# A change to a kernel

A Trainium2 kernel in Tile. Each change is traced through the code before it is run; then its result is given, and at the end why.

## The inputs

From the reference program:

~~~python
D_MODEL = 1024
BATCH = 1
SEQ = 256
DEPTH = 2
DEC_BATCH = 1
DEC_SEQ = 1024
PAST_LEN = 512
GRID_W = 64
D_MIX = 2 * D_MODEL
A_INNER = D_MIX // 2
A_HEAD_DIM = 64
A_HEADS = A_INNER // A_HEAD_DIM
A_GROUPS = 4
A_HPG = A_HEADS // A_GROUPS
A_D_STATE = 128
A_GN = A_GROUPS * A_D_STATE
A_CONV = 4
A_CONV_CH = A_INNER + 2 * A_GN
A_CHUNK = 128
A_IN = A_INNER + A_CONV_CH + 2 * A_HEADS
B_CH = D_MIX // 2
B_CONV = 31
B_IN = 3 * B_CH
L0_IN = A_IN + B_IN
L0_OUT = A_INNER + B_CH
C_WIDTH = D_MIX
C_GROUPS = 16
C_GROUP_DIM = C_WIDTH // C_GROUPS
C_CHUNK = 128
L1_IN = 3 * C_WIDTH
ALPHA = (2 * DEPTH) ** 0.25
BETA = (8 * DEPTH) ** -0.25
LN_EPS = 1e-5
RMS_EPS = 1e-5
POS_BASE = 10000.0
kernel_name = "hybrid_ssd_conformer_gmlp_diffusion_step"
_first_inputs = setup_inputs
_narrow_inputs = setup_inputs
~~~

The reference program's inputs, by name, type and shape:

~~~text
x_prompt: float32 [1, 256, 1024]
x_sample: float32 [1, 1024, 1024]
state_ssd_fwd_l0: float32 [1, 16, 64, 128]
state_ssd_bwd_l0: float32 [1, 16, 64, 128]
c: float32 [1, 1024]
c_ctx: float32 [1024]
ada_w_l0: float32 [1024, 3072]
ada_b_l0: float32 [3072]
w_in_l0: float32 [1024, 6176]
a_conv_w_l0: float32 [4, 2048]
a_conv_b_l0: float32 [2048]
a_dt_bias_f_l0: float32 [16]
a_dt_bias_b_l0: float32 [16]
a_log_f_l0: float32 [16]
a_log_b_l0: float32 [16]
a_d_l0: float32 [16]
a_norm_w_l0: float32 [1024]
b_conv_w_l0: float32 [31, 1024]
b_conv_b_l0: float32 [1024]
b_ln_g_l0: float32 [1024]
b_ln_b_l0: float32 [1024]
w_out_l0: float32 [2048, 1024]
ln_g_l0: float32 [1024]
ln_b_l0: float32 [1024]
ada_w_l1: float32 [1024, 3072]
ada_b_l1: float32 [3072]
w_in_l1: float32 [1024, 6144]
c_ln_g_l1: float32 [2048]
c_ln_b_l1: float32 [2048]
c_ws_l1: float32 [16, 128, 128]
c_bs_l1: float32 [16, 128]
w_out_l1: float32 [2048, 1024]
ln_g_l1: float32 [1024]
ln_b_l1: float32 [1024]
~~~

## The kernel

This version passes the check below. Parts that the changes do not touch are left out, as marked.

~~~python
from contextlib import ExitStack
import concourse.bass as bass
import concourse.tile as tile
from concourse import mybir
F32 = mybir.dt.float32
F32R = mybir.dt.float32r
AF = mybir.ActivationFunctionType
ALU = mybir.AluOpType
MULT, ADD, SUB, MAX, MIN, POW = ALU.mult, ALU.add, ALU.subtract, ALU.max, ALU.min, ALU.pow
# ... lines 10 to 19 stand in the diff
    _o += _w
NCOLS = _o
NROWS = 80
class Steps:
# ... lines 24 to 40 left out
    def flush(self):
        while self.q:
            self.q.pop()[1]()
def build(tc, I, O):
    nc = tc.nc
    V, S, G, PE, SP = nc.vector, nc.scalar, nc.gpsimd, nc.tensor, nc.sync
    with ExitStack() as ctx:
        sb = ctx.enter_context(tc.tile_pool(name="sb", bufs=1))
        pp = ctx.enter_context(tc.tile_pool(name="pp", bufs=1, space=bass.MemoryType.PSUM))
        dr = ctx.enter_context(tc.tile_pool(name="dr", bufs=1, space=bass.MemoryType.DRAM))
        Rh = sb.tile([128, NT, 8, 128], F32R, name="Rh")
# ... lines 52 to 58 stand in the diff
        def dram(name, shape):
            return O[name] if name in O else dr.tile(shape, F32, name=name)
        zD = dram("zD", [NT, 128, 1024])
# ... lines 62 to 68 left out
        grD = dram("grD", [2, 2, 1024])
# ... lines 70 to 72 left out
        fo = [0]
        def falloc(n, at=None):
            if at is not None:
                return F[:, at:at + n]
            a = F[:, fo[0]:fo[0] + n]
            fo[0] += n
            assert fo[0] <= NF, fo[0]
            return a
        cols = falloc(NCOLS)
        def col(name, a=0, b=None):
            o, w = COLS[name]
            return cols[:, o + a:o + (a + 1 if b is None else b)]
        ident = col("ident", 0, 128)
        trif = col("trif", 0, 128)
        trib = col("trib", 0, 128)
        ones = col("ones", 0, 128)
        rows = falloc(NROWS)
        sc = falloc(16)
        mod0 = falloc(48)
        mod1 = falloc(48)
# ... lines 93 to 107 stand in the diff
        def tch(ap):
            return ap.rearrange("p (t c) -> p t c", c=128)
        def bc(ap, n):
            return ap.rearrange("p (a o) -> p a o", o=1).to_broadcast([ap.shape[0], ap.shape[1], n])
        def bcm(ap, n):
            return ap.rearrange("p (o a) -> p o a", o=1).to_broadcast([ap.shape[0], n, ap.shape[1]])
        def mm(out, a, b, st, sp):
            PE.matmul(out=out, lhsT=a, rhs=b, start=st, stop=sp)
# ... lines 116 to 126 left out
        pieces = []
        def ring3(i):
            return Wr[:, i % 3, :], Wr[:, 3 + i % 3, :]
        class WStream:
# ... lines 131 to 134 left out
            def load(self):
# ... lines 136 to 138 left out
                src, n, _ = pieces[i]
                SP.dma_start(out=raw[i % 2][:, 0:n], in_=src)
                self.loaded += 1
            def need(self, i):
                while self.split_n <= i and self.split_n < len(pieces):
                    j = self.split_n
                    while self.loaded <= j:
                        self.load()
                    src, n, slot = pieces[j]
                    h, l = slot()
                    r = raw[j % 2][:, 0:n]
                    S.activation(out=h[:, 0:n], in_=r, func=AF.Copy)
                    e = V if self.eng == "v" else G
                    e.tensor_tensor(out=l[:, 0:n], in0=r, in1=h[:, 0:n].bitcast(F32), op=SUB)
                    pieces[j] = (src, n, (h, l))
                    self.split_n += 1
                    while self.loaded < self.split_n + 2 and self.loaded < len(pieces):
                        self.load()
            def get(self, i):
                self.need(i)
                return pieces[i][2]
        W = WStream()
        def add_piece(src, n, slot):
            pieces.append((src, n, slot))
            return len(pieces) - 1
        SUBS = [(0, 2), (2, 4), (6, 4)]
        def cm_sub(bank, wp, s):
# ... lines 166 to 168 left out
            for k in range(8):
# ... lines 170 to 172 left out
                mm(out, a, rl, False, False)
                mm(out, b, rh, False, k == 7)
        def tm_tile(out, wps, t, w):
            for k in range(8):
                h, l = wps[k // 4]
                q = k % 4
                a, b = h[:, q * w:(q + 1) * w], l[:, q * w:(q + 1) * w]
                rh, rl = Rh[:, t, k, :], Rl[:, t, k, :]
                mm(out, rh, a, k == 0, False)
# ... lines 182 to 191 stand in the diff
                cm_sub(b, wp, s)
                evac(s, b)
                sd.tick(T256 if s == 0 else T512)
        def split_r(t, src, eng):
            rh = Rh[:, t].rearrange("p k c -> p (k c)")
            rl = Rl[:, t].rearrange("p k c -> p (k c)")
            S.activation(out=rh, in_=src, func=AF.Copy)
            eng.tensor_tensor(out=rl, in0=src, in1=rh.bitcast(F32), op=SUB)
        def transposes(dst, srcs):
            for i, s in enumerate(srcs):
                PE.transpose(dst[:, i * 128:(i + 1) * 128], s, ident)
        with tc.manual_schedule():
            X0 = sb.tile([128, XW], F32, tag="X", name="X0")
            def xa(o, n):
                return X0[:, o:o + n]
            SP.dma_start(out=cols, in_=I["cols"])
# ... lines 208 to 284 stand in the diff
            u2 = xa(0, 1326)
            us = [cin[0], cin[1], u2]
# ... lines 287 to 293 stand in the diff
                G.memset(u[:, 0:15], 0.0)
                G.memset(u[:, 271:286], 0.0)
                G.memset(u[:, 1310:1325], 0.0)
            USEG = [(15, 256), (286, 512), (798, 512)]
            def conv31_steps(m):
                u, aD, aP = us[m % 3], accD[m % 2], accP[m % 2]
                wc = lambda k: col("cw31", m * 31 + k)
                n = 1295
                nd = 31 - POOL_TAPS
                st = []
# ... lines 304 to 312 left out
                def fin():
                    V.tensor_tensor(out=aD[:, 0:n], in0=aD[:, 0:n], in1=aP[:, 0:n], op=ADD)
                    SP.dma_start(out=cD[m, :, 0:256], in_=aD[:, 0:256])
                    SP.dma_start(out=cD[m, :, 256:1280], in_=aD[:, 271:1295])
                pi = 0
                for k in range(nd):
                    st.append((1.0, d0 if k == 0 else (lambda k=k: dk(k))))
                    while pi < POOL_TAPS and (pi + 1) * nd <= (k + 1) * POOL_TAPS:
                        st.append((0.0, (lambda k=nd + pi, f=(pi == 0): pk(k, f))))
# ... lines 322 to 365 stand in the diff
                ta, tb = sum(w for w, _ in a) or 1, sum(w for w, _ in b) or 1
                out, ia, ib, ca, cb = [], 0, 0, 0.0, 0.0
                while ia < len(a) or ib < len(b):
                    if ib >= len(b) or (ia < len(a) and ca / ta <= cb / tb):
                        out.append(a[ia]); ca += a[ia][0]; ia += 1
# ... lines 371 to 383 stand in the diff
                    n = SUBS[s][1] * 128
                    S.activation(out=sig[s], in_=b[:, 0:n], func=AF.Sigmoid)
                def e_val(s, b):
                    o, n = USEG[s]
                    V.tensor_tensor(out=u[:, o:o + n], in0=b[:, 0:n], in1=sig[s], op=MULT)
                def e_gate(s, b):
                    n = SUBS[s][1] * 128
                    t = sgt[(m * 3 + s) % 3]
                    S.activation(out=t[:, 0:n], in_=b[:, 0:n], func=AF.Silu)
# ... lines 393 to 398 stand in the diff
            lxn = [xa(4096 + i * 1024, 1024) for i in range(2)]
            lmb = [xa(6144 + i * 1024, 1024) for i in range(2)]
            def ln_stats(banks):
# ... lines 402 to 411 left out
            def lnb_steps():
                st = []
                tmp = {}
                def ld(t):
                    SP.dma_start(out=lct[t % 2].rearrange("p (m c) -> p m c", c=128),
                                 in_=cD[:, :, t * 128:(t + 1) * 128].rearrange("m p c -> p m c"))
                    SP.dma_start(out=lsg[t % 2].rearrange("p (m c) -> p m c", c=128),
                                 in_=sgD[:, :, t * 128:(t + 1) * 128].rearrange("m p c -> p m c"))
                def a(t):
# ... lines 421 to 424 left out
                    bk = [sd_bank(), sd_bank()]
# ... lines 426 to 430 left out
                def b(t):
                    x = lxn[t % 2]
                    bk = [sd_bank(), sd_bank()]
# ... lines 434 to 436 left out
                    for m in range(8):
                        S.activation(out=o[:, m * 128:(m + 1) * 128], in_=bk[m // 4][:, (m % 4) * 128:(m % 4 + 1) * 128],
                                     func=AF.Silu, scale=col("blng", m), bias=col("blnb", m))
                    G.tensor_tensor(out=o, in0=o, in1=lsg[t % 2], op=MULT)
                    SP.dma_start(out=mBD[t], in_=o)
                    if t + 2 < NT:
                        ld(t + 2)
                for t in range(NT + 1):
                    if t < NT:
                        st.append((1.0, (lambda t=t: a(t))))
                    if t >= 1:
# ... lines 448 to 454 stand in the diff
            yt = [falloc(256) for _ in range(2)]
            dtr = falloc(80)
            dtw = [zsil[1][:, 0:80], zsil[1][:, 80:160]]
            assert fo[0] <= NF
# ... lines 459 to 469 stand in the diff
                dt, Ac, eA, wd, dec = dts[g % 2]
                x = dtr
                n, r = dtw
                V.tensor_scalar(out=n, in0=x, scalar1=-1.0, scalar2=None, op0=MULT)
                V.tensor_tensor(out=n, in0=n, in1=x, op=MIN)
                S.activation(out=n, in_=n, func=AF.Exp)
# ... lines 476 to 487 left out
                for d in range(2):
                    V.tensor_tensor(out=dA[:, d * 40:(d + 1) * 40].rearrange("p (c h) -> p c h", h=4),
                                    in0=dt[:, d * 40:(d + 1) * 40].rearrange("p (c h) -> p c h", h=4),
                                    in1=bcm(arow[:, d * 16 + 4 * g:d * 16 + 4 * g + 4], NT), op=MULT)
            def dt_chain2(g):
                dt, Ac, eA, wd, dec = dts[g % 2]
                dA = dtw[0]
                bk = sd_bank()
                mm(bk[:, 0:40], trif, dA[:, 0:40], True, True)
                mm(bk[:, 40:80], trib, dA[:, 40:80], True, True)
                mm(bk[:, 80:160], ones, dA, True, True)
# ... lines 499 to 515 stand in the diff
                    return slice(d * 40 + c * 4, d * 40 + c * 4 + 4)
                def h4(ap):
                    return ap.rearrange("p (h d) -> p h d", d=64)
                def tk(c):
                    return tok[:, c * 512:(c + 1) * 512]
                def prep(c):
                    o = coff(c)
                    bk = sd_bank()
                    transposes(bk, [x0[:, o:o + 128], x1[:, o:o + 128], Bm[:, o:o + 128]])
# ... lines 525 to 553 stand in the diff
                        SP.dma_start(out=a[:, d * 512:(d + 1) * 512],
# ... lines 555 to 622 stand in the diff
                        ab_load(c + 2)
                def scc(c):
                    y = yt[c % 2]
                    bk = sd_bank()
                    transposes(bk, [y[:, 0:128], y[:, 128:256]])
# ... lines 628 to 646 stand in the diff
                zp, b4 = wG[g]
                sd.begin(pend, 78.0 if g else 26.0)
                pend = []
                W.eng = "v"
                W.need(zp[1])
                W.need(zp[1] + 1)
                wps = [W.get(zp[0]), W.get(zp[1])]
                for t in range(NT):
# ... lines 655 to 662 stand in the diff
                    sd.tick(T256)
                dt_chain(g)
# ... lines 665 to 667 left out
                for j in range(4):
# ... lines 669 to 677 left out
                    def e_c(s, b, ib=ib):
                        o, n = [(2, 256), (260, 512), (772, 512)][s]
                        S.activation(out=ib[:, o:o + n], in_=b[:, 0:n], func=AF.Copy)
                    cm_block(b4[j], e_c)
                    w4 = lambda k: col("cw4", ch * 4 + k)
                    V.tensor_scalar(out=ob, in0=ib[:, 0:1282], scalar1=w4(0), scalar2=None, op0=MULT)
                    for k in (1, 2, 3):
                        V.scalar_tensor_tensor(out=ob, in0=ib[:, k:k + 1282], scalar=w4(k), in1=ob, op0=MULT, op1=ADD)
# ... lines 686 to 691 stand in the diff
                def ld(t):
                    SP.dma_start(out=rawt[t % 2], in_=mix[t])
                ld(0)
                ld(1)
                done = [0]
                def sp(t):
                    while done[0] <= t and done[0] < NT:
# ... lines 699 to 746 left out
            def out_second(mix, wl, ysrc, pre, fin, rawt, yrt, eng):
                sd.begin([], 1.0)
                def ld(t):
                    SP.dma_start(out=rawt[t % 2], in_=mix[t])
# ... lines 751 to 766 left out
                for t in range(NT):
                    sp(t + 1)
                    bk = [mm_bank(), mm_bank()]
# ... lines 770 to 799 left out
            def fin0(t, bk, y):
# ... lines 801 to 810 left out
                def late():
                    b2 = [sd_bank(), sd_bank()]
                    for h in range(2):
                        transposes(b2[h], [o[:, (4 * h + i) * 128:(4 * h + i + 1) * 128] for i in range(4)])
                    for k in range(8):
                        src = b2[k // 4][:, (k % 4) * 128:(k % 4 + 1) * 128]
                        dst = y[:, k * 128:(k + 1) * 128]
                        if k % 2:
                            S.activation(out=dst, in_=src, func=AF.Identity, scale=A1[:, 2 * k + r:2 * k + r + 1],
                                         bias=B1[:, 2 * k + r:2 * k + r + 1])
# ... lines 821 to 884 left out
            def mixg(g, s):
                t0, nt = SUBS[s]
                bk = sd_bank()
# ... lines 888 to 892 left out
            def norm_steps(g):
                st = []
# ... lines 895 to 903 left out
            for g in range(16):
                if 1 <= g < 15:
                    vload(g + 1)
                st = []
                if g < 15:
                    st = norm_steps(g + 1) + [(4.0, (lambda s=s: mixg(g + 1, s))) for s in range(3)]
                sd.begin(st, 26.0)
                s_ = st_[g % 2]
                def e_u(s, b):
# ... lines 913 to 920 left out
                    sl_ = s_[:, t0 * 128:(t0 + nt) * 128]
# ... lines 922 to 977 left out
def _layout(inp):
    import numpy as np
    f = lambda n: np.asarray(inp[n])
    A = {}
# ... lines 982 to 987 left out
    def cmb(w, s):
        return w[:, s:s + 128].reshape(8, 128, 128).transpose(1, 0, 2).reshape(128, 1024)
    def tmp2(w, idx):
        b = w[:, idx].reshape(2, 4, 128, len(idx)).transpose(0, 2, 1, 3)
        return b.reshape(2, 128, 4 * len(idx))
    w = f("w_in_l0")
    A["wB"] = np.stack([np.stack([cmb(w, o + 128 * m) for o in (4128, 3104, 5152)]) for m in range(8)])
    A["wA"] = np.stack([np.stack([cmb(w, 1024 + 256 * g), cmb(w, 1152 + 256 * g), cmb(w, 2048 + 128 * g), cmb(w, 2560 + 128 * g)])
                        for g in range(4)])
    A["wz"] = np.stack([tmp2(w, np.concatenate([np.arange(256 * g, 256 * g + 256), 3072 + 4 * g + np.arange(4),
# ... lines 998 to 1004 stand in the diff
    w1 = f("w_in_l1")
    A["wv"] = np.stack([tmp2(w1, 2048 + np.arange(256 * nb, 256 * nb + 256)) for nb in range(8)])
    A["wug"] = np.stack([np.stack([cmb(w1, 128 * g), cmb(w1, 4096 + 128 * g)]) for g in range(16)])
    A["cws"] = f("c_ws_l1").transpose(0, 2, 1)
    A["cbs"] = f("c_bs_l1").reshape(-1)
    A["clng"] = f("c_ln_g_l1")
    A["clnb"] = f("c_ln_b_l1")
    for n, k in (("lng0r", "ln_g_l0"), ("lnb0r", "ln_b_l0"), ("lng1r", "ln_g_l1"), ("lnb1r", "ln_b_l1")):
        A[n] = f(k)
    A["stf"] = f("state_ssd_fwd_l0")[0].reshape(1024, 128).T
    A["stb"] = f("state_ssd_bwd_l0")[0].reshape(1024, 128).T
    cond = np.stack([f("c_ctx"), f("c")[0]], 0)
    i = np.arange(128)
    parts = {
        "ident": np.eye(128, dtype=np.float32),
# ... lines 1020 to 1025 stand in the diff
        "cb4": pcol(f("a_conv_b_l0")), "normw": pcol(f("a_norm_w_l0")),
        "cw31": f("b_conv_w_l0").T.reshape(8, 128, 31).transpose(1, 0, 2).reshape(128, 248),
        "cb31": pcol(f("b_conv_b_l0")), "blng": pcol(f("b_ln_g_l0")), "blnb": pcol(f("b_ln_b_l0")),
        "lng0": pcol(f("ln_g_l0")), "lnb0": pcol(f("ln_b_l0")),
# ... lines 1030 to 1036 stand in the diff
    c = np.arange(64, dtype=np.float32)[:, None] * fr
    er = np.concatenate([np.sin(r), np.cos(r)], -1)
    ec = np.concatenate([np.sin(c), np.cos(c)], -1)
    A["posr_t"], A["posc_t"] = er, ec
    A["posr_c"] = er.T.reshape(4, 128, 16).transpose(1, 0, 2).reshape(128, 64)
    A["posc_c"] = ec.T.reshape(4, 128, 64).transpose(1, 0, 2).reshape(128, 256)
    return {k: np.ascontiguousarray(v) for k, v in A.items()}
_OUTS = {"yp": (256, 1024), "ys": (1024, 1024), "hf": (128, 1024), "hb": (128, 1024)}
def kernel(**inputs):
# ... lines 1046 to 1048 left out
    A = _layout(inputs)
    nc = bacc.Bacc("TRN2", target_bir_lowering=False, num_devices=1)
    I = {k: nc.dram_tensor("in_" + k, v.shape, mybir.dt.from_np(v.dtype), kind="ExternalInput").ap() for k, v in A.items()}
    O = {k: nc.dram_tensor("out_" + k, s, F32, kind="ExternalOutput").ap() for k, s in _OUTS.items()}
# ... lines 1053 to 1060 left out
~~~

## The check

Each version is built for the chip and then run in the instruction-level simulator with its race detector on. The run must end, and the outputs must be finite and agree with the reference within bounds. A version can fail by a data race, a semaphore race, a deadlock, NaN or inf, wrong values, a read of memory that it has not written, or a refusal by the build. The simulator fills memory that was never written with NaN and refuses most reads of bytes that still belong to an earlier tile. Tile gives a tile its slot at its first write; tiles of one tag take their slots in the order in which the code first writes them, while other ready work may be reordered; a deadlock over slots is found when the kernel is built.

## Change 1, to the kernel above

~~~diff
--- before.py
+++ after.py
@@ -10,10 +10,10 @@
 ALPHA = 4.0 ** 0.25
 EPS = 1e-5
 NT = 10
-POOL_TAPS = 8
+POOL_TAPS = 7
 COLS = {}
 _o = 0
-for _n, _w in [("ident", 128), ("trif", 128), ("trib", 128), ("ones", 128), ("cond", 16),
+for _n, _w in [("ident", 128), ("trif", 128), ("trib", 128), ("ones", 128), ("cond", 16), ("sel", 2),
                ("adab0", 24), ("adab1", 24), ("cw4", 64), ("cb4", 16), ("normw", 8),
                ("cw31", 248), ("cb31", 8), ("blng", 8), ("blnb", 8), ("lng0", 8), ("lnb0", 8)]:
     COLS[_n] = (_o, _w)
@@ -52,7 +52,8 @@
         Rl = sb.tile([128, NT, 8, 128], F32R, name="Rl")
         WS = 1056
         Wr = sb.tile([128, 6, WS], F32R, name="Wr")
-        NF = 16128
+        C4 = sb.tile([128, 8, 4], F32R, name="C4")
+        NF = 16096
         F = sb.tile([128, NF], F32, name="F")
         XW = 10240
         PS = [pp.tile([128, 512], F32, name=f"ps{i}") for i in range(8)]
@@ -93,15 +94,17 @@
         A1 = falloc(16)
         B1 = falloc(16)
         arow = falloc(32)
+        normh = falloc(8)
         mhalf = falloc(16)
         dts = [[falloc(80) for _ in range(5)] for _ in range(2)]
         raw = [falloc(WS) for _ in range(2)]
         FB = fo[0]
         mmi = [0]
+        nmm = [3]
         sdi = [0]
         def mm_bank():
             mmi[0] += 1
-            return PS[(mmi[0] - 1) % 4]
+            return PS[(mmi[0] - 1) % nmm[0]]
         def sd_bank():
             sdi[0] += 1
             return PS[4 + (sdi[0] - 1) % 4]
@@ -182,10 +185,10 @@
                 mm(out, rh, b, False, False)
                 mm(out, rl, a, False, k == 7)
         sd = Steps()
+        ada_at = {}
         T256, T512 = 2.6, 5.2
         def cm_block(pi, evac):
-            W.get(pi)
-            W.need(pi + 1)
+            W.need(pi + (2 if pi in ada_at else 1))
             wp = W.get(pi)
             for s in range(3):
                 b = mm_bank()
@@ -208,77 +211,109 @@
             S.dma_start(out=rows, in_=I["rows"].partition_broadcast(128))
             posr = falloc(64)
             posc = falloc(256)
+            V.memset(mhalf, -0.5)
+            V.tensor_scalar(out=normh, in0=col("normw", 0, 8), scalar1=0.5, scalar2=None, op0=MULT)
+            S.activation(out=arow, in_=rows[:, 32:64], func=AF.Exp)
+            V.tensor_scalar(out=arow, in0=arow, scalar1=-1.0, scalar2=None, op0=MULT)
+            S.activation(out=sc, in_=col("cond", 0, 16), func=AF.Silu)
+            sc2 = sc.rearrange("p (k r) -> p k r", r=2)
+            S.activation(out=C4[:, :, 0:2], in_=sc2, func=AF.Copy)
+            V.tensor_tensor(out=C4[:, :, 2:4], in0=sc2, in1=C4[:, :, 0:2].bitcast(F32), op=SUB)
             S.dma_start(out=posr, in_=I["posr_c"])
             S.dma_start(out=posc, in_=I["posc_c"])
-            gb = falloc(1024)
-            S.dma_start(out=gb[0:2], in_=I["adab_g"][0].partition_broadcast(2))
-            V.memset(mhalf, -0.5)
-            S.activation(out=sc, in_=col("cond", 0, 16), func=AF.Silu)
-            S.activation(out=arow, in_=rows[:, 32:64], func=AF.Exp)
-            V.tensor_scalar(out=arow, in0=arow, scalar1=-1.0, scalar2=None, op0=MULT)
-            gates = falloc(1024)
-            def ada_cols(layer, ct, rawt, bank):
-                for k in range(8):
-                    mm(bank[:, 2 * ct:2 * ct + 2], rawt[:, k * 128:(k + 1) * 128], sc[:, 2 * k:2 * k + 2], k == 0, k == 7)
-            def ada_gate(layer, ct, rawt, bank):
-                for k in range(8):
-                    mm(bank[0:2, (ct % 4) * 128:(ct % 4) * 128 + 128], sc[:, 2 * k:2 * k + 2], rawt[:, k * 128:(k + 1) * 128], k == 0, k == 7)
-            adaraw = [xa(i * 1024, 1024) for i in range(10)]
-            order = []
+            def ada_piece(pi, q, bank):
+                h, l = W.get(pi)
+                for kk in range(2):
+                    k = 2 * q + kk
+                    mm(bank[0:4, :], C4[:, k, :], h[:, kk * 512:(kk + 1) * 512], k == 0, False)
+                    mm(bank[0:4, :], C4[:, k, :], l[:, kk * 512:(kk + 1) * 512], False, k == 7)
+            def ada_rows(rowt, bank, layer, j):
+                SP.dma_start(out=rowt[4:5, :], in_=I["adab"][layer:layer + 1, j * 512:(j + 1) * 512])
+                V.tensor_copy(rowt[0:4, :], bank[0:4, :])
+            def ada_cols(rowt, bank, mod, j):
+                for c in range(4):
+                    mm(bank[:, 2 * c:2 * c + 2], rowt[0:5, c * 128:(c + 1) * 128], col("sel", 0, 2)[0:5], True, True)
+                V.tensor_copy(mod[:, 8 * j:8 * j + 8], bank[:, 0:8])
+            def ada_gate(rowt, bank, layer, j):
+                mm(bank[0:2, :], col("sel", 0, 2)[0:5], rowt[0:5, :], True, True)
+                V.tensor_copy(rowt[0:2, :], bank[0:2, :])
+                SP.dma_start(out=grD[layer, :, (j - 4) * 512:(j - 3) * 512], in_=rowt[0:2, :])
+            aord = (0, 2, 1, 3)
+            wa0 = {j: [add_piece(I["ada0"][j, q], 1024, (lambda i=len(pieces): ring3(i))) for q in range(4)] for j in aord}
+            W.need(0)
+            xb = [falloc(1280) for _ in range(4)] + [xa(i * 1280, 1280) for i in range(4)]
+            tf = [falloc(1280) for _ in range(2)]
+            ar = [xa(5120 + i * 512, 512) for i in range(2)]
             for k in range(8):
-                order += [k, 8 + k]
-            order += list(range(16, 24))
-            xb = [falloc(1280) for _ in range(4)]
-            tf = [falloc(1280) for _ in range(2)]
-            li = [0]
-            def ada_load0(n):
-                while li[0] < min(n, 24):
-                    i = li[0]
-                    SP.dma_start(out=adaraw[i % 10], in_=I["ada0"][order[i]])
-                    li[0] += 1
-            for k in range(4):
                 S.dma_start(out=xb[k], in_=I["xT"][k])
-            ada_load0(10)
-            abank = PS[0]
-            mod0v = mod0.rearrange("p (c r) -> p c r", r=2)
-            for k in range(8):
-                for ct in (k, 8 + k):
-                    i = order.index(ct)
-                    ada_cols(0, ct, adaraw[i % 10], PS[k % 4])
-                    ada_load0(i + 11)
-                    V.tensor_tensor(out=mod0v[:, ct, :], in0=PS[k % 4][:, 2 * ct:2 * ct + 2],
-                                    in1=col("adab0", ct).to_broadcast([128, 2]), op=ADD)
-                V.tensor_scalar(out=mod0v[:, 8 + k, :], in0=mod0v[:, 8 + k, :], scalar1=1.0, scalar2=None, op0=ADD)
-                x = xb[k % 4]
-                xl = x[:, 256:1280].rearrange("p (r c) -> p r c", c=64)
+                xl = xb[k][:, 256:1280].rearrange("p (r c) -> p r c", c=64)
                 if k < 4:
                     pe_ = bc(posr[:, k * 16:(k + 1) * 16], 64)
                 else:
                     pe_ = bcm(posc[:, (k - 4) * 64:(k - 3) * 64], 16)
                 G.tensor_tensor(out=xl, in0=xl, in1=pe_, op=ADD)
-                t = tf[k % 2]
-                for r, (a, b) in enumerate(((0, 256), (256, 1280))):
-                    V.tensor_scalar(out=t[:, a:b], in0=x[:, a:b], scalar1=mod0v[:, 8 + k, r:r + 1],
-                                    scalar2=mod0v[:, k, r:r + 1], op0=MULT, op1=ADD)
-                if k + 4 < 8:
-                    S.dma_start(out=xb[k % 4], in_=I["xT"][k + 4])
-                S.activation(out=Rh[:, :, k, :], in_=tch(t), func=AF.Copy)
-                V.tensor_tensor(out=Rl[:, :, k, :], in0=tch(t), in1=Rh[:, :, k, :].bitcast(F32), op=SUB)
-            for ct in range(16, 24):
-                i = order.index(ct)
-                ada_gate(0, ct - 16, adaraw[i % 10], PS[4 + (ct - 16) // 4])
-            for h in range(2):
-                V.tensor_tensor(out=gates[0:2, h * 512:(h + 1) * 512], in0=PS[4 + h][0:2, :],
-                                in1=gb[0:2, h * 512:(h + 1) * 512], op=ADD)
-            S.dma_start(out=grD[0], in_=gates[0:2])
+            for n, j in enumerate(aord):
+                bank = PS[n % 2]
+                for q in range(4):
+                    W.need(wa0[j][q] + 1)
+                    ada_piece(wa0[j][q], q, bank)
+                ada_rows(ar[n % 2], bank, 0, j)
+                ada_cols(ar[n % 2], PS[2], mod0, j)
+                if j < 2:
+                    continue
+                sl_ = mod0[:, 8 * j:8 * j + 8]
+                V.tensor_scalar(out=sl_, in0=sl_, scalar1=1.0, scalar2=None, op0=ADD)
+                for k in range((j - 2) * 4, (j - 2) * 4 + 4):
+                    x, t = xb[k], tf[k % 2]
+                    for r, (a, b) in enumerate(((0, 256), (256, 1280))):
+                        V.tensor_scalar(out=t[:, a:b], in0=x[:, a:b], scalar1=mod0[:, 16 + 2 * k + r:17 + 2 * k + r],
+                                        scalar2=mod0[:, 2 * k + r:2 * k + r + 1], op0=MULT, op1=ADD)
+                    S.activation(out=Rh[:, :, k, :], in_=tch(t), func=AF.Copy)
+                    V.tensor_tensor(out=Rl[:, :, k, :], in0=tch(t), in1=Rh[:, :, k, :].bitcast(F32), op=SUB)
             fo[0] = FB
-            wB = [[add_piece(I["wB"][m, j], 1024, (lambda i=len(pieces): ring3(i))) for j in range(3)] for m in range(8)]
+            def add3(src, n=1024):
+                i = len(pieces)
+                return add_piece(src, n, lambda: ring3(i))
+            adaq = [(0, j, q) for j in (4, 5) for q in range(4)] + [(1, j, q) for j in range(6) for q in range(4)]
+            adaq.reverse()
+            def add_cm(src, with_ada):
+                i = add3(src)
+                if with_ada and adaq:
+                    l, j, q = adaq.pop()
+                    ada_at[i] = (l, j, q)
+                    add3(I[f"ada{l}"][j, q])
+                return i
+            wB = [[add_cm(I["wB"][m, j], 3 * m + j >= 8) for j in range(3)] for m in range(8)]
             wG = []
             for g in range(4):
-                z = [add_piece(I["wz"][g, q], 1056, (lambda i=len(pieces): ring3(i))) for q in range(2)]
-                b4 = [add_piece(I["wA"][g, j], 1024, (lambda i=len(pieces): ring3(i))) for j in range(4)]
+                z = [add3(I["wz"][g, q], 1056) for q in range(2)]
+                b4 = [add_cm(I["wA"][g, j], True) for j in range(4)]
                 wG.append((z, b4))
-            wOB = [[add_piece(I["wout0"][1, nb, q], 1024, (lambda i=len(pieces): ring3(i))) for q in range(2)] for nb in range(4)]
+            wOB = [[add3(I["wout0"][1, nb, q]) for q in range(2)] for nb in range(4)]
+            assert not adaq
+            zsil = [falloc(256) for _ in range(2)]
+            rowt = F[:, fo[0] - 512:fo[0]]
+            def ada_next(i):
+                if i not in ada_at:
+                    return
+                l, j, q = ada_at[i]
+                bank = PS[3]
+                ada_piece(i + 1, q, bank)
+                if q < 3:
+                    return
+                ada_rows(rowt, bank, l, j)
+                if j >= 4:
+                    ada_gate(rowt, bank, l, j)
+                    return
+                ada_cols(rowt, bank, mod1, j)
+                if j == 3:
+                    m1 = mod1.rearrange("p (c r) -> p c r", r=2)
+                    a1 = A1.rearrange("p (c r) -> p c r", r=2)
+                    b1 = B1.rearrange("p (c r) -> p c r", r=2)
+                    V.tensor_scalar(out=a1, in0=m1[:, 8:16, :], scalar1=1.0, scalar2=None, op0=ADD)
+                    V.tensor_tensor(out=b1, in0=a1, in1=bc(col("lnb0", 0, 8), 2), op=MULT)
+                    V.tensor_tensor(out=b1, in0=b1, in1=m1[:, 0:8, :], op=ADD)
+                    V.tensor_tensor(out=a1, in0=a1, in1=bc(col("lng0", 0, 8), 2), op=MULT)
             cin = [falloc(1326) for _ in range(2)]
             cm = [falloc(1282) for _ in range(4)]
             cmflat = F[:, fo[0] - 4 * 1282:fo[0]]
@@ -287,7 +322,6 @@
             accD = [xa(1326, 1296), xa(2622, 1296)]
             accP = [xa(3918, 1296), xa(5214, 1296)]
             tmpP = xa(6510, 1296)
-            ada1raw = [xa(7806 + i * 1024, 1024) for i in range(2)]
             sig = [cmflat[:, 0:256], cmflat[:, 256:768], cmflat[:, 768:1280]]
             sgt = [cmflat[:, 1280 + i * 512:1280 + (i + 1) * 512] for i in range(3)]
             for u in us:
@@ -322,44 +356,6 @@
                         pi += 1
                 st.append((1.0, fin))
                 return st
-            def ada1_steps():
-                st = []
-                def ld(i):
-                    SP.dma_start(out=ada1raw[i % 2], in_=I["ada1"][i])
-                def cs(ct):
-                    b = PS[4]
-                    ada_cols(1, ct, ada1raw[ct % 2], b)
-                    if ct + 2 < 24:
-                        ld(ct + 2)
-                def gt(ct):
-                    ada_gate(1, ct - 16, ada1raw[ct % 2], PS[5 + (ct - 16) // 4])
-                    if ct + 2 < 24:
-                        ld(ct + 2)
-                def first():
-                    ld(0)
-                    ld(1)
-                def fin():
-                    m1 = mod1.rearrange("p (c r) -> p c r", r=2)
-                    V.tensor_tensor(out=m1[:, 0:16, :], in0=PS[4][:, 0:32].rearrange("p (c r) -> p c r", r=2),
-                                    in1=bc(col("adab1", 0, 16), 2), op=ADD)
-                    a1 = A1.rearrange("p (c r) -> p c r", r=2)
-                    b1 = B1.rearrange("p (c r) -> p c r", r=2)
-                    V.tensor_scalar(out=a1, in0=m1[:, 8:16, :], scalar1=1.0, scalar2=None, op0=ADD)
-                    V.tensor_tensor(out=b1, in0=a1, in1=bc(col("lnb0", 0, 8), 2), op=MULT)
-                    V.tensor_tensor(out=b1, in0=b1, in1=m1[:, 0:8, :], op=ADD)
-                    V.tensor_tensor(out=a1, in0=a1, in1=bc(col("lng0", 0, 8), 2), op=MULT)
-                    gs = cmflat[:, 2816:3840]
-                    gbt = cmflat[:, 3840:4864]
-                    SP.dma_start(out=gbt[0:2], in_=I["adab_g"][1].partition_broadcast(2))
-                    for h in range(2):
-                        V.tensor_tensor(out=gs[0:2, h * 512:(h + 1) * 512], in0=PS[5 + h][0:2, :],
-                                        in1=gbt[0:2, h * 512:(h + 1) * 512], op=ADD)
-                    SP.dma_start(out=grD[1], in_=gs[0:2])
-                st.append((1.0, first))
-                for ct in range(24):
-                    st.append((1.0, (lambda ct=ct: (cs if ct < 16 else gt)(ct))))
-                st.append((1.0, fin))
-                return st
             def merge(a, b):
                 if not b:
                     return a
@@ -371,13 +367,9 @@
                     else:
                         out.append(b[ib]); cb += b[ib][0]; ib += 1
                 return out
-            ada1 = ada1_steps()
+            W.eng = "g"
             for m in range(8):
                 st = conv31_steps(m - 1) if m else []
-                if 1 <= m <= 6:
-                    k = (len(ada1) + 6 - m) // (7 - m)
-                    st = merge(st, ada1[:k])
-                    ada1 = ada1[k:]
                 sd.begin(st, 39.0)
                 u = us[m % 3]
                 def e_glu(s, b):
@@ -393,6 +385,7 @@
                     S.dma_start(out=sgD[m, :, SUBS[s][0] * 128:SUBS[s][0] * 128 + n], in_=t[:, 0:n])
                 for j, e in enumerate((e_glu, e_val, e_gate)):
                     cm_block(wB[m][j], e)
+                    ada_next(wB[m][j])
             pend = conv31_steps(7)
             lct = [xa(i * 1024, 1024) for i in range(2)]
             lsg = [xa(2048 + i * 1024, 1024) for i in range(2)]
@@ -448,7 +441,6 @@
                         st.append((1.0, (lambda t=t - 1: b(t))))
                 return st
             lnb = lnb_steps()
-            zsil = [falloc(256) for _ in range(2)]
             zst = [falloc(256) for _ in range(2)]
             mst = [falloc(256)]
             AB = [falloc(1024) for _ in range(2)]
@@ -459,11 +451,9 @@
             tok = xa(0, 5120)
             Hb = xa(5120, 2560)
             Hf = [xa(7680 + i * 256, 256) for i in range(2)]
-            Mt = xa(8192, 256)
-            cbfb = xa(8448, 256)
-            X2 = [xa(8704 + i * 256, 256) for i in range(2)]
-            tt = xa(9216, 512)
-            hm = [xa(9728 + i * 256, 256) for i in range(2)]
+            cbd = xa(8192, 1024)
+            cbfb = xa(9216, 256)
+            X2 = [xa(9472 + i * 256, 256) for i in range(3)]
             def coff(c):
                 return c * 128 if c < 2 else 258 + (c - 2) * 128
             def dt_chain(g):
@@ -499,17 +489,17 @@
                 b2 = sd_bank()
                 mm(b2[0:40, 0:128], dA[:, 0:40], trif, True, True)
                 mm(b2[0:40, 128:256], dA[:, 40:80], trib, True, True)
-                V.tensor_copy(Ac, bk[:, 0:80])
+                V.tensor_scalar(out=Ac, in0=bk[:, 0:80], scalar1=-1.0, scalar2=None, op0=MULT)
                 ro = zsil[0]
                 V.tensor_copy(ro[0:40, :], b2[0:40, 0:256])
                 SP.dma_start(out=abD[g].rearrange("d p i -> p d i"), in_=ro[0:40, :].rearrange("p (d i) -> p d i", i=128))
                 S.activation(out=eA, in_=bk[:, 0:80], func=AF.Exp)
                 S.activation(out=dec, in_=bk[:, 80:160], func=AF.Exp)
-                V.tensor_tensor(out=wd, in0=bk[:, 80:160], in1=Ac, op=SUB)
+                V.tensor_tensor(out=wd, in0=bk[:, 80:160], in1=Ac, op=ADD)
                 S.activation(out=wd, in_=wd, func=AF.Exp)
                 V.tensor_tensor(out=wd, in0=wd, in1=dt, op=MULT)
             def ssd_steps(g, cms):
-                dt, Ac, eA, wd, dec = dts[g % 2]
+                dt, nA, eA, wd, dec = dts[g % 2]
                 x0, x1, Bm, Cm = cms
                 st = []
                 def sl(d, c):
@@ -525,29 +515,32 @@
                     mm(bk[:, 384:512], Bm[:, o:o + 128], Cm[:, o:o + 128], True, True)
                     S.activation(out=tk(c), in_=bk[:, :], func=AF.Copy)
                 def xw(c, d):
-                    G.tensor_tensor(out=h4(X2[c % 2]), in0=h4(tk(c)[:, 0:256]), in1=bc(wd[:, sl(d, c)], 64), op=MULT)
+                    G.tensor_tensor(out=h4(X2[c % 3]), in0=h4(tk(c)[:, 0:256]), in1=bc(wd[:, sl(d, c)], 64), op=MULT)
                 def hbv(c):
                     return Hb[:, c * 256:(c + 1) * 256]
-                def p1(c):
-                    if c == 9:
+                def upd(out, h, c, d, s_):
+                    for i in range(4):
+                        q = slice(i * 64, (i + 1) * 64)
+                        V.scalar_tensor_tensor(out=out[:, q], in0=h[:, q], scalar=dec[:, sl(d, c)][:, i:i + 1], in1=s_[:, q],
+                                               op0=MULT, op1=ADD)
+                border = [9, 8, 7, 6, 5, 4, 3, 1, 0]
+                def p1(n):
+                    c = border[n]
+                    if n == 0:
                         SP.dma_start(out=hbv(9), in_=I["stb"][:, g * 256:(g + 1) * 256])
-                        xw(9, 1)
-                    if c == 2:
-                        xw(1, 1)
-                        return
+                        SP.dma_start(out=Hf[0], in_=I["stf"][:, g * 256:(g + 1) * 256])
+                        xw(border[0], 1)
+                        xw(border[1], 1)
                     bk = sd_bank()
-                    mm(bk[:, 0:256], tk(c)[:, 256:384], X2[c % 2], True, True)
-                    nxt = {3: None, 1: 0, 0: None}.get(c, c - 1)
-                    if nxt is not None:
-                        xw(nxt, 1)
+                    mm(bk[:, 0:256], tk(c)[:, 256:384], X2[c % 3], True, True)
+                    if n + 2 < 9:
+                        xw(border[n + 2], 1)
                     if c == 1:
                         V.tensor_copy(hbv(0), bk[:, 0:256])
                         return
-                    o = hm[0] if c == 0 else hbv(c - 1)
-                    G.tensor_tensor(out=h4(hm[c % 2]), in0=h4(hbv(c)), in1=bc(dec[:, sl(1, c)], 64), op=MULT)
-                    V.tensor_tensor(out=o, in0=hm[c % 2], in1=bk[:, 0:256], op=ADD)
+                    upd(hbv(1) if c == 0 else hbv(c - 1), hbv(c), c, 1, bk[:, 0:256])
                     if c == 0:
-                        SP.dma_start(out=O["hb"][:, g * 256:(g + 1) * 256], in_=hm[0])
+                        SP.dma_start(out=O["hb"][:, g * 256:(g + 1) * 256], in_=hbv(1))
                 def ab_load(c):
                     a = AB[c % 2]
                     for d in range(2):
@@ -555,68 +548,61 @@
                                      in_=abD[g, d, c * 4:c * 4 + 4, :].rearrange("h i -> (h i)").partition_broadcast(128))
                     SP.dma_start(out=zst[c % 2], in_=zD[c, :, g * 256:(g + 1) * 256])
                 def sa(c):
-                    if c == 0:
-                        ab_load(0)
-                        ab_load(1)
                     a = AB[c % 2]
+                    cbt = tk(c)[:, 384:512]
+                    G.tensor_tensor(out=cbfb[:, 0:128], in0=cbt, in1=trif, op=MULT)
+                    G.tensor_tensor(out=cbfb[:, 128:256], in0=cbt, in1=trib, op=MULT)
                     for d in range(2):
                         for h in range(4):
                             o = d * 512 + h * 128
-                            G.tensor_scalar(out=a[:, o:o + 128], in0=a[:, o:o + 128], scalar1=Ac[:, sl(d, c)][:, h:h + 1],
-                                            scalar2=0.0, op0=SUB, op1=MIN)
-                    G.tensor_tensor(out=a[:, 0:512], in0=a[:, 0:512], in1=a[:, 512:1024], op=ADD)
-                    S.activation(out=a[:, 512:1024], in_=a[:, 0:512], func=AF.Exp)
-                    cbt = tk(c)[:, 384:512]
-                    V.tensor_tensor(out=cbfb[:, 0:128], in0=cbt, in1=trif, op=MULT)
-                    V.tensor_tensor(out=cbfb[:, 128:256], in0=cbt, in1=trib, op=MULT)
-                    for h in range(4):
-                        m_ = a[:, h * 128:(h + 1) * 128]
-                        V.tensor_scalar(out=m_, in0=cbfb[:, 0:128], scalar1=dt[:, sl(0, c)][:, h:h + 1], scalar2=None, op0=MULT)
-                        V.scalar_tensor_tensor(out=m_, in0=cbfb[:, 128:256], scalar=dt[:, sl(1, c)][:, h:h + 1], in1=m_, op0=MULT, op1=ADD)
-                    V.tensor_tensor(out=a[:, 0:512], in0=a[:, 0:512], in1=a[:, 512:1024], op=MULT)
+                            S.activation(out=a[:, o:o + 128], in_=a[:, o:o + 128], func=AF.Exp, bias=nA[:, sl(d, c)][:, h:h + 1])
+                            G.tensor_scalar(out=cbd[:, o:o + 128], in0=cbfb[:, d * 128:(d + 1) * 128],
+                                            scalar1=dt[:, sl(d, c)][:, h:h + 1], scalar2=None, op0=MULT)
                     if c != 9:
                         xw(c, 0)
+                    for d in range(2):
+                        o = slice(d * 512, (d + 1) * 512)
+                        V.scalar_tensor_tensor(out=a[:, o], in0=a[:, o], scalar=1.0, in1=cbd[:, o], op0=MIN, op1=MULT)
+                    V.tensor_tensor(out=a[:, 0:512], in0=a[:, 0:512], in1=a[:, 512:1024], op=ADD)
                 def sb_(c):
                     a = AB[c % 2]
                     o = coff(c)
                     b1, b2 = sd_bank(), sd_bank()
                     hf = Hf[c % 2]
-                    if c == 2:
-                        SP.dma_start(out=hf, in_=I["stf"][:, g * 256:(g + 1) * 256])
                     hasf, hasb = c != 0, c != 1
                     if hasb:
                         mm(b2[:, 256:512], Cm[:, o:o + 128], hbv(c), True, True)
                     if c != 9:
-                        mm(b1[:, 256:512], tk(c)[:, 256:384], X2[c % 2], True, True)
+                        mm(b1[:, 256:512], tk(c)[:, 256:384], X2[c % 3], True, True)
                     if hasf:
                         mm(b2[:, 0:256], Cm[:, o:o + 128], hf, True, True)
                     for h in range(4):
                         mm(b1[:, h * 64:(h + 1) * 64], a[:, h * 128:(h + 1) * 128], tk(c)[:, h * 64:(h + 1) * 64], True, True)
                     if c == 0:
                         V.tensor_copy(Hf[1], b1[:, 256:512])
+                    elif c == 1:
+                        upd(hbv(0), hf, c, 0, b1[:, 256:512])
+                        SP.dma_start(out=O["hf"][:, g * 256:(g + 1) * 256], in_=hbv(0))
                     elif c != 9:
-                        q = Hf[(c + 1) % 2]
-                        G.tensor_tensor(out=h4(hm[0]), in0=h4(hf), in1=bc(dec[:, sl(0, c)], 64), op=MULT)
-                        if c == 1:
-                            V.tensor_tensor(out=hm[1], in0=hm[0], in1=b1[:, 256:512], op=ADD)
-                            SP.dma_start(out=O["hf"][:, g * 256:(g + 1) * 256], in_=hm[1])
-                        else:
-                            V.tensor_tensor(out=q, in0=hm[0], in1=b1[:, 256:512], op=ADD)
+                        upd(Hf[(c + 1) % 2], hf, c, 0, b1[:, 256:512])
                     y = yt[c % 2]
-                    xd = Mt
-                    G.tensor_tensor(out=h4(xd), in0=h4(tk(c)[:, 0:256]), in1=bc(rows[:, 64 + 4 * g:68 + 4 * g], 64), op=MULT)
-                    V.tensor_tensor(out=y, in0=xd, in1=b1[:, 0:256], op=ADD)
+                    for h in range(4):
+                        q = slice(h * 64, (h + 1) * 64)
+                        V.scalar_tensor_tensor(out=y[:, q], in0=tk(c)[:, q], scalar=rows[:, 64 + 4 * g + h:65 + 4 * g + h], in1=b1[:, q],
+                                               op0=MULT, op1=ADD)
                     for d, has in ((0, hasf), (1, hasb)):
                         if has:
-                            q = tt[:, d * 256:(d + 1) * 256]
-                            V.tensor_tensor(out=h4(q), in0=h4(b2[:, d * 256:(d + 1) * 256]), in1=bc(eA[:, sl(d, c)], 64), op=MULT)
-                            G.tensor_tensor(out=y, in0=y, in1=q, op=ADD)
-                    G.tensor_tensor(out=y, in0=y, in1=zst[c % 2], op=MULT)
+                            for h in range(4):
+                                q = slice(h * 64, (h + 1) * 64)
+                                V.scalar_tensor_tensor(out=y[:, q], in0=b2[:, d * 256 + h * 64:d * 256 + (h + 1) * 64],
+                                                       scalar=eA[:, sl(d, c)][:, h:h + 1], in1=y[:, q], op0=MULT, op1=ADD)
+                    z = zst[c % 2]
+                    G.tensor_tensor(out=y, in0=y, in1=z, op=MULT)
                     ss = small(1)
-                    S.activation(out=Mt, in_=y, func=AF.Square, accum_out=ss)
+                    S.activation(out=z, in_=y, func=AF.Square, accum_out=ss)
                     t1 = small(1)
                     rs = small(1)
-                    G.tensor_scalar(out=t1, in0=ss, scalar1=1.0 / 256, scalar2=EPS, op0=MULT, op1=ADD)
+                    G.tensor_scalar(out=t1, in0=ss, scalar1=1.0 / 1024, scalar2=EPS, op0=MULT, op1=ADD)
                     G.tensor_tensor(out=rs, in0=t1, in1=mhalf[:, 0:1], op=POW)
                     S.activation(out=y, in_=y, func=AF.Identity, scale=rs)
                     if c + 2 < NT:
@@ -628,19 +614,25 @@
                     m_ = mst[0]
                     for i in range(2):
                         S.activation(out=m_[:, i * 128:(i + 1) * 128], in_=bk[:, i * 128:(i + 1) * 128], func=AF.Identity,
-                                     scale=col("normw", 2 * g + i))
+                                     scale=normh[:, 2 * g + i:2 * g + i + 1])
                     S.dma_start(out=mAD[c, :, 2 * g * 128:(2 * g + 2) * 128], in_=m_)
+                def ab01():
+                    ab_load(0)
+                    ab_load(1)
                 for c in range(NT):
                     st.append((0.7, (lambda c=c: prep(c))))
-                for c in range(9, -1, -1):
-                    st.append((1.0, (lambda c=c: p1(c))))
-                for c in range(NT + 2):
+                for n in range(9):
+                    st.append((0.7, (lambda n=n: p1(n))))
+                    if n == 4:
+                        st.append((0.0, ab01))
+                st.append((1.0, lambda: sa(0)))
+                for c in range(NT + 1):
                     if c < NT:
-                        st.append((2.0, (lambda c=c: sa(c))))
-                    if 1 <= c <= NT:
-                        st.append((3.0, (lambda c=c - 1: sb_(c))))
-                    if c >= 2:
-                        st.append((0.5, (lambda c=c - 2: scc(c))))
+                        st.append((1.5, (lambda c=c: sb_(c))))
+                    if c >= 1:
+                        st.append((0.5, (lambda c=c - 1: scc(c))))
+                    if c + 1 < NT:
+                        st.append((1.5, (lambda c=c + 1: sa(c))))
                 return st
             ci = [0]
             for g in range(4):
@@ -655,8 +647,9 @@
                     b = mm_bank()
                     tm_tile(b[:, 0:264], wps, t, 264)
                     zt = zsil[t % 2]
-                    S.activation(out=zt, in_=b[:, 0:256], func=AF.Silu)
-                    S.dma_start(out=zD[t, :, g * 256:(g + 1) * 256], in_=zt)
+                    S.activation(out=zt, in_=b[:, 0:256], func=AF.Tanh, scale=0.5)
+                    V.scalar_tensor_tensor(out=zt, in0=zt, scalar=1.0, in1=b[:, 0:256], op0=ADD, op1=MULT)
+                    SP.dma_start(out=zD[t, :, g * 256:(g + 1) * 256], in_=zt)
                     V.tensor_tensor(out=dtr.rearrange("p (d c h) -> p d c h", d=2, h=4)[:, :, t, :],
                                     in0=b[:, 256:264].rearrange("p (d h) -> p d h", h=4),
                                     in1=rows[:, 0:32].rearrange("p (d h) -> p d h", h=16)[:, :, 4 * g:4 * g + 4], op=ADD)
@@ -686,6 +679,7 @@
                     S.activation(out=ob, in_=ob, func=AF.Silu, bias=col("cb4", ch))
                     if j == 0:
                         dt_chain2(g)
+                    ada_next(b4[j])
                 pend = pend + ssd_steps(g, cms)
             def out_first(mix, wl, ydst, rawt, yst, eng, tmain=104.0, steps=()):
                 sd.begin(list(steps), tmain)
@@ -998,7 +992,7 @@
                                                 3088 + 4 * g + np.arange(4)])) for g in range(4)])
     for l in (0, 1):
         a = f(f"ada_w_l{l}")
-        A[f"ada{l}"] = np.stack([cmb(a, 128 * i) for i in range(24)])
+        A[f"ada{l}"] = a.reshape(4, 2, 128, 6, 512).transpose(3, 0, 2, 1, 4).reshape(6, 4, 128, 1024)
         wo = f(f"w_out_l{l}")
         A[f"wout{l}"] = np.stack([np.stack([tmp2(wo[h * 1024:(h + 1) * 1024], np.arange(256 * nb, 256 * nb + 256))
                                             for nb in range(4)]) for h in range(2)])
@@ -1020,6 +1014,7 @@
         "trif": (i[:, None] <= i[None, :]).astype(np.float32),
         "trib": (i[:, None] >= i[None, :]).astype(np.float32),
         "ones": np.ones((128, 128), np.float32),
+        "sel": np.array([[1, 0], [0, 1], [1, 0], [0, 1], [1, 1]] + [[0, 0]] * 123, np.float32),
         "cond": cond.reshape(2, 8, 128).transpose(2, 1, 0).reshape(128, 16),
         "adab0": pcol(f("ada_b_l0")), "adab1": pcol(f("ada_b_l1")),
         "cw4": f("a_conv_w_l0").T.reshape(16, 128, 4).transpose(1, 0, 2).reshape(128, 64),
@@ -1030,7 +1025,7 @@
     }
     A["cols"] = np.concatenate([parts[n] for n in COLS], 1)
     A["rows"] = np.concatenate([f("a_dt_bias_f_l0"), f("a_dt_bias_b_l0"), f("a_log_f_l0"), f("a_log_b_l0"), f("a_d_l0")])
-    A["adab_g"] = np.stack([f("ada_b_l0")[2048:], f("ada_b_l1")[2048:]])
+    A["adab"] = np.stack([f("ada_b_l0"), f("ada_b_l1")])
     q = np.arange(256, dtype=np.float32) / np.float32(256)
     fr = (np.float32(1.0) / (np.float32(10000.0) ** q)).astype(np.float32)
     r = np.arange(16, dtype=np.float32)[:, None] * fr
~~~

### Trace

1. Hunks in order.
- POOL_TAPS 8 to 7; `sel` added to cols.
- `C4` added, NF 16128 to 16096.
- `normh`; `nmm = [3]`, so `mm_bank` cycles PS[0..2].
- `cm_block` looks two pieces ahead where an ada piece follows.
- Startup: ada weights become W pieces, with row results in `ar`, banks PS[0], PS[1], PS[2]; `xb` spreads into X0.
- `add_cm`/`ada_next`: 32 ada pieces interleaved, accumulating in PS[3]; `rowt` overlays `zsil`.
- `ada1_steps` removed; `W.eng = "g"`.
- X map: `cbd`, three `X2`; `Mt`, `tt`, `hm` gone.
- `Ac` negated; `p1`, `sa`, `sb_` and the step order rewritten.
- Gate `zt` through Tanh; `normh`; host layouts `ada*`, `sel`, `adab`.

2. Space, in bytes per partition. Rh 40960, Rl 40960, Wr 25344, C4 8·4·4 = 128, F 16096·4 = 64384, X 40960: 212736. The old sum was 122880 + 25344 + 64512 = 212736, the same. About 208 KiB (212992) is usable by the Trainium skill's SBUF page, so it fits.

3. Inside F. NCOLS = 512+16+2+48+64+16+8+248+40 = 954. Then rows 1034, sc 1050, mods 1146, A1/B1 1178, arow 1210, normh 1218, mhalf 1234, dts 2034, raw 4146. Startup, without `small`: 4146+320+5120+2560 = 12146. Main, likewise without it: zsil 4658, cin 7310, cm 12438, zst 12950, mst 13206, AB 15254, yt 15766, dtr 15846, below 16096. The body of `small` is left out, so its place is not judged.

4. POOL_TAPS = 7 gives nd = 24. Are all pool taps issued? `(pi + 1) * nd <= (k + 1) * POOL_TAPS`: pi=0 at k=3, pi=6 needs 168 ≤ 7(k+1), k=23, the last trip. All seven appear.

5. Ada numbers. Host row q·256+kk·128+p, column j·512+c goes to [j,q,p,kk,c]; `k = 2 * q + kk` and `kk*512` match. C4 columns are hi r0, hi r1, lo r0, lo r1; `sel` rows [1,0],[0,1],[1,0],[0,1],[1,1] sum hi, lo and bias. `ada_cols` writes column 8j+2c+r = 2·ct+r. Scale for k sits at 16+2k+r, as read. Order 0,2,1,3: j=2 handles k 0..3 with shift j=0; j=3 handles 4..7 with shift j=1. Layout closes.

6. Operands: lhsT [128,4] and rhs [128,512], both F32R, out bank[0:4,:], one bank. The select matmul has K=5, both operands F32 from partition 0. Row 4 of `rowt` comes from the DMA and rows 0..3 from `V.tensor_copy`, so all five are written. The gate product is [2,512], one bank, and lands in `grD[layer, :, (j-4)*512...]`, filling both halves.

7. PS[3] holds a sum across four `ada_next` calls. Could another group clear its bits? `mm_bank` gives 0..2, `sd_bank` 4..7; the clear is per bank and quadrant by the PSUM page. Start only at k==0, stop at k==7. `ada_cols` starts later groups only after the copy out, and each is a single matmul. No printed line disturbs it. Whether left-out lines hold more than three mm banks at once cannot be seen; `bk = [mm_bank(), mm_bank()]` holds two.

8. Weight ring. Startup pieces 0..15; `W.need(wa0[j][q] + 1)` at 16 stops on `len(pieces)`. wB starts at 16. Ada starts at 3m+j = 8, giving 16 in B, plus 16 in wA: 32 = 8+24, the assert holds. At a cm piece i with ada i+1, `need(i+2)` fills slot (i+2)%3, which was i−1's. That piece's last matmul comes from the previous `ada_next` or `cm_block`, already issued. At `z`: slots zp0, zp1 and b4[0] differ; need(b4[0]+2) reuses zp0 and zp1 after all tm_tiles. At b4[3] of g=3 the lookahead is wOB[0][0], which exists. Each split is a tracked write after those reads.

9. `rowt` on `zsil`: does it kill dA in `dtw`? `dt_chain(g)` fills zsil[1]; `dt_chain2(g)` runs at j==0 before `ada_next(b4[0])`. Its `ro` DMA is an earlier tracked read. Each use of `rowt` begins and ends in one call, so nothing is carried there.

10. X map: cbd 8192–9216, cbfb to 9472, X2 3·256 to 10240 = XW. Exact fit.

11. X2 slots over border 9,8,7,6,5,4,3,1,0: 0,2,1,0,2,1,0,1,0. At n=0, xw(7) writes slot 1 while 8 waits in 2. At n=5 (c=4, slot 1) xw(1) refills 1 after its matmul; 3 waits in slot 0. At n=6 (c=3, slot 0) xw(0) refills 0. Last: n=8 reads slot 0, then sa(0) rewrites it. Nothing is lost.

12. States. c=3 writes hbv(2); c=1 writes hbv(0); c=0 writes hbv(1), unused by sb_(1) since hasb is false. sb_(1) reuses hbv(0) after sb_(0) read it. Hf[0] gets stf at n=0; sb_(0) writes Hf[1], sb_(1) writes no Hf, sb_(2) reads Hf[0]. In the next group, the reload of Hf[0] follows sb_(8), its last reader. Good.

13. Order: sa(0), sb_(0), sa(1), sb_(1), scc(0)… `ab01` loads AB and zst at n==4, after the previous group's last use and after abD and zD of this g were issued. `z` doubles as Square output before `ab_load(c+2)` refills it. yt[c%2] is transposed before sb_(c+2).

14. Decay: exp(a+nA) then min 1, against the old min 0 then exp. On masked entries the argument is positive and may be large: can Exp overflow? 128 steps of |A|·dt above about 88 give inf. `op0=MIN` turns it to 1, and cbd there is 0, so the product is 0: no NaN arises. Whether an inf between instructions counts depends on inputs and simulator settings not printed. The two directions meet only on the diagonal, where both are exp(0); the sum equals the old form. `wd` uses ADD with the negated Ac, consistent.

15. Gate: (tanh(z/2)+1)·z = 2·silu(z). ss is four times larger, `1/1024` restores the mean, and `normh` halves the product left... checking: y doubled, rs from the undoubled mean, so the half is right. Each V instruction in `upd`, `sb_` and zt takes one PSUM input; G reads only SBUF.

16. Weighing: no printed line fails. The main doubts are the transient inf of step 14 and the unseen users of three banks. The riskiest new access is PS[3] accumulating across blocks, closed by `return PS[(mmi[0] - 1) % nmm[0]]` with nmm 3. The forecast is a pass, with E as the nearest failure.

Verdict before the run: it passes the check (chance of passing: 66 in 100).

### Result

The version produced NaN or inf.

~~~text
NonfiniteError: dt.float32@F_67_set+13526:[[16096, 128], [1, 128]]_acted has 520 nonfinite elements, 3.173828125%
~~~

## Trying a fix

Step 14 names the overflow. The 128-wide `_acted` write at F+13526 is likely its per-head `AF.Exp` in `AB[0]`: 13206 plus 320, where left-out `small` likely takes 192. Its 520 nonfinite elements arise before `op0=MIN`. The repair is to clamp the argument at zero before Exp.

~~~diff
--- before.py
+++ after.py
@@ -556,5 +556,7 @@
                         for h in range(4):
                             o = d * 512 + h * 128
-                            S.activation(out=a[:, o:o + 128], in_=a[:, o:o + 128], func=AF.Exp, bias=nA[:, sl(d, c)][:, h:h + 1])
+                            V.tensor_scalar(out=a[:, o:o + 128], in0=a[:, o:o + 128], scalar1=nA[:, sl(d, c)][:, h:h + 1],
+                                            scalar2=0.0, op0=ADD, op1=MIN)
+                            S.activation(out=a[:, o:o + 128], in_=a[:, o:o + 128], func=AF.Exp)
                             G.tensor_scalar(out=cbd[:, o:o + 128], in0=cbfb[:, d * 128:(d + 1) * 128],
                                             scalar1=dt[:, sl(d, c)][:, h:h + 1], scalar2=None, op0=MULT)
~~~

`nA` holds the negated sum, so ADD followed by MIN with 0.0 restores the old argument, and Exp stays near or below 1. Masked entries still meet zeros in `cbd`, and the later MIN is harmless. No space is added; eight in-place Vector instructions per chunk are tracked like the old ones. The remaining risk is a later fault that the early stop hid, in the shared `PS[3]`, the `X2` slots or left-out bank users. Chance of passing: 85 in 100.

The patched version passed the check.

The pass confirms that bounding each exponent at zero before Exp removes the nonfinite values; the patched version was not run on a chip. The patch cures the fault and gives up only the bias fused into Exp. It does not "restore the old argument": the old Exp took the sum of both directions' clamped terms. The 192 columns for `small` remain a guess at left-out lines. The later `op0=MIN` could likely go; no run tested that.

## Why change 1 failed

The rule is that an exponent must be bounded before Exp, on the masked entries too. The passing kernel did so with `scalar2=0.0, op0=SUB, op1=MIN`; float32 exp overflows above about 88.7. The check lists NaN or inf as a failure, and the message shows that a nonfinite intermediate counts, even if later clamped.

By the code's arithmetic min(inf, 1) = 1 times a masked 0 gives 0, so likely only the checker objects; not run.

The trace in hindsight. Step 14 reached the right line and the right threshold ("128 steps of |A|·dt above about 88 give inf"), then set it aside because `op0=MIN` repairs the value and because it "depends on inputs and simulator settings not printed". The check lists NaN or inf as a failure without confining it to the outputs, so the later clamp did not settle the doubt. The removed line was the only bound on the argument of Exp, and an average |A|·dt near 0.7 per step is enough to overflow over one chunk. Step 16 should have ranked this above a pass; its "no printed line fails" is false, since the Exp line stands in the diff.

Step 3 puts `AB` at 13206, from which the message's address is not a multiple of 128 columns away. A shift of 64 or 192 columns from an allocation in lines left out would fit. Step 16's other doubt, unseen users of the three banks, did not show; the patched version keeps the three-bank cycle.

To carry over. When a clamp moves from before an exponential to after it, bound the exponent on the masked entries too: this check rejects an inf in an intermediate even where a later min and a zero mask remove it.
